# A change to a kernel

A Trainium2 kernel in Tile. Each change is traced through the code before it is run; then its result is given, and at the end why.

## The inputs

From the reference program:

~~~python
D_MODEL = 1024
BATCH = 1
SEQ = 256
DEPTH = 2
GRID_W = 64
CTX_LEN = 256
HEAD_DIM = 64
ATTN_WIDTH = D_MODEL // 2
RET_WIDTH = D_MODEL // 4
POOL_WIDTH = D_MODEL // 4
ATTN_Q_HEADS = ATTN_WIDTH // HEAD_DIM
ATTN_KV_HEADS = 2
ATTN_GROUP = ATTN_Q_HEADS // ATTN_KV_HEADS
KV_WIDTH = ATTN_KV_HEADS * HEAD_DIM
RET_HEADS = RET_WIDTH // HEAD_DIM
POOL_WINDOWS = (2, 4, 8, 16)
POOL_GROUP = POOL_WIDTH // len(POOL_WINDOWS)
MIX_WIDTH = ATTN_WIDTH + RET_WIDTH + POOL_WIDTH
IN_WIDTH = ATTN_WIDTH + 2 * KV_WIDTH + 4 * RET_WIDTH + POOL_WIDTH
Q_BLOCK = 128
RET_CHUNK = 128
ROPE_THETA = 10000.0
D_FF = ((8 * D_MODEL // 3 + 127) // 128) * 128
N_EXPERTS = 8
TOP_K = 2
N_DENSE = (DEPTH + 1) // 2
N_MOE = DEPTH // 2
NORM_EPS = 1e-6
kernel_name = 'hybrid_attn_retention_pool_moe_dit'
_drawn_inputs = setup_inputs
def setup_inputs(seed: int = 0) -> dict:
    key = jax.random.key(seed)
    ks = jax.random.split(key, 26)
    nrm = lambda k, shape, s: jax.random.normal(k, shape, jnp.float32) * s
    base_gamma = 1.0 - 2.0 ** (-5.0 - jnp.arange(RET_HEADS, dtype=jnp.float32))
    base_logit = jnp.log(base_gamma) - jnp.log1p(-base_gamma)
    return {
        'x': nrm(ks[0], (BATCH, SEQ, D_MODEL), 1.0),
        'c': nrm(ks[1], (BATCH, D_MODEL), 1.0),
        'ctx': nrm(ks[2], (BATCH, CTX_LEN, D_MODEL), 1.0),
        'c_ctx': nrm(ks[3], (D_MODEL,), 1.0),
        'w_mod': nrm(ks[4], (DEPTH, D_MODEL, 6 * D_MODEL), 0.5 * D_MODEL ** -0.5),
        'b_mod': nrm(ks[5], (DEPTH, 6 * D_MODEL), 0.02),
        'norm_pre_mix': 1.0 + nrm(ks[6], (DEPTH, D_MODEL), 0.05),
        'norm_post_mix': 1.0 + nrm(ks[7], (DEPTH, D_MODEL), 0.05),
        'norm_pre_ffn': 1.0 + nrm(ks[8], (DEPTH, D_MODEL), 0.05),
        'norm_post_ffn': 1.0 + nrm(ks[9], (DEPTH, D_MODEL), 0.05),
        'w_in': nrm(ks[10], (DEPTH, D_MODEL, IN_WIDTH), D_MODEL ** -0.5),
        'w_out': nrm(ks[11], (DEPTH, MIX_WIDTH, D_MODEL), MIX_WIDTH ** -0.5),
        'q_norm': 1.0 + nrm(ks[12], (DEPTH, HEAD_DIM), 0.05),
        'k_norm': 1.0 + nrm(ks[13], (DEPTH, HEAD_DIM), 0.05),
        'ret_decay_logit': jnp.broadcast_to(base_logit, (DEPTH, 2, RET_HEADS)) + nrm(ks[14], (DEPTH, 2, RET_HEADS), 0.1),
        'pool_w': nrm(ks[15], (DEPTH, len(POOL_WINDOWS), POOL_GROUP, POOL_GROUP), POOL_GROUP ** -0.5),
        'pool_scale': 1.0 + nrm(ks[16], (DEPTH, POOL_WIDTH), 0.05),
        'ffn_w1': nrm(ks[17], (N_DENSE, D_MODEL, D_FF), D_MODEL ** -0.5),
        'ffn_w3': nrm(ks[18], (N_DENSE, D_MODEL, D_FF), D_MODEL ** -0.5),
        'ffn_w2': nrm(ks[19], (N_DENSE, D_FF, D_MODEL), D_FF ** -0.5),
        'moe_router': nrm(ks[20], (N_MOE, D_MODEL, N_EXPERTS), D_MODEL ** -0.5),
        'moe_w1': nrm(ks[21], (N_MOE, N_EXPERTS, D_MODEL, D_FF), D_MODEL ** -0.5),
        'moe_w3': nrm(ks[22], (N_MOE, N_EXPERTS, D_MODEL, D_FF), D_MODEL ** -0.5),
        'moe_w2': nrm(ks[23], (N_MOE, N_EXPERTS, D_FF, D_MODEL), D_FF ** -0.5),
    }
def setup_inputs(seed=0):
    import zlib
    import numpy as np
    out = dict(_drawn_inputs(seed))
    spreads = {}
    factors = {'q_norm': 7.82, 'k_norm': 8.0}
    for name, (base, spread) in spreads.items():
        noise = np.random.default_rng([zlib.crc32(name.encode()), seed]).standard_normal(out[name].shape)
        drawn = base * np.exp(spread * noise) if base else spread * noise
        out[name] = __import__('jax').numpy.asarray(drawn.astype(out[name].dtype))
    for name, factor in factors.items():
        out[name] = (out[name] * factor).astype(out[name].dtype)
    return out
~~~

## The kernel

This version passes the check below. Parts that the changes do not touch are left out, as marked.

~~~python
import math
from contextlib import ExitStack
from itertools import chain
import numpy as np
import concourse.bass as bass
import concourse.tile as tile
from concourse import mybir
F32 = mybir.dt.float32
F32R = mybir.dt.float32r
I32 = mybir.dt.int32
AF = mybir.ActivationFunctionType
OP = mybir.AluOpType
DVE, ACT, PE = mybir.EngineType.DVE, mybir.EngineType.Activation, mybir.EngineType.PE
AX = mybir.AxisListType
PSUM = bass.MemoryType.PSUM
DRAM = bass.MemoryType.DRAM
D = 1024
KB = 8
SEQ = 256
FF = 2816
FB = 22
NE = 8
EPS = 1e-6
WINDOWS = (2, 4, 8, 16)
SLOTS = (128, 160, 128, 128, 128, 64, 64, 64)
RUNS = ((0,), (2,), (3,), (4,), (7,), (1, 6), (5,))
SCRATCH = 4096
RING2, RING3 = 3, 6
MA = 3
NFILL, SPL, FILLS = 2, 4, (1, 1)
SPIN0, SPIN1, SPIN2 = 15, 5, 2
LENT = {11: "few64"}
C_ID, C_TRI, C_IOTA, C_I8, C_CAP, C_COS, C_SIN, C_END = np.cumsum([0, 128, 128, 256, 8, 8, 128, 128]).tolist()
def shape_constants():
    c = np.zeros((128, C_END), np.float32)
    c[:, C_ID:C_ID + 128] = np.eye(128)
    c[:, C_TRI:C_TRI + 128] = np.triu(np.ones((128, 128)), 1)
    c[:, C_IOTA:C_IOTA + 256] = np.arange(256)
    c[:, C_I8:C_I8 + 8] = np.arange(8)
    c[:, C_CAP:C_CAP + 8] = SLOTS
    n = 16
    inv = (np.float32(10000.0) ** (-np.arange(n, dtype=np.float32) / n)).astype(np.float32)
    t = np.arange(SEQ)
    pos = np.stack([t // 64, t % 64], 1).astype(np.float32)
    ang = (pos[:, :, None] * inv).astype(np.float32).astype(np.float64)
    cos = np.stack([np.cos(ang), np.cos(ang)], 2).reshape(2, 128, 64)
    sin = np.stack([-np.sin(ang), np.sin(ang)], 2).reshape(2, 128, 64)
    for i in range(2):
        c[:, C_COS + 64 * i:C_COS + 64 * i + 64] = cos[i]
        c[:, C_SIN + 64 * i:C_SIN + 64 * i + 64] = sin[i]
    dist = (np.arange(384)[None, :] - 128 - np.arange(128)[:, None]).astype(np.float32)
    pool = np.zeros((4, SEQ, SEQ))
    for g, w in enumerate(WINDOWS):
        lo = np.clip(t - w // 2, 0, SEQ)
        hi = np.clip(t + w // 2, 0, SEQ)
        m = t[:, None]
        pool[g] = ((m >= lo) & (m < hi)) / (hi - lo) - (m == t)
    pool = pool.reshape(4, 2, 128, SEQ).transpose(2, 1, 0, 3).reshape(128, 2 * 4 * SEQ)
    return c, dist, np.ascontiguousarray(pool.astype(np.float32))
def finish(steps):
    for _ in steps:
        pass
def weave(main, side, ratio):
    due = 0.0
    for _ in main:
        due += ratio
        while due >= 1:
            due -= 1
            next(side, None)
class Net:
    def __init__(self, tc, I, out, dbg=None):
        self.tc, self.nc, self.I, self.out, self.dbg = tc, tc.nc, I, out, dbg or {}
    def dump(self, name, ap):
        if name in self.dbg:
            self.nc.gpsimd.dma_start(self.dbg[name], ap)
    def latest(self, *engines):
        done = self.nc.cur_bb.bb.instructions
        return [next(i for i in reversed(done) if i.engine == e) for e in engines]
    def behind(self, instructions):
        es = ExitStack()
        for i in instructions:
            es.enter_context(self.tc.issue_after(i))
        return es
    def mm(self):
        return self.ps.tile([128, 512], F32, name="mm", tag="mm", bufs=4)
    def at(self):
        return self.ps.tile([128, 512], F32, name="at", tag="at", bufs=self.nat)
    def md(self):
        return self.ps.tile([128, 512], F32, name="md", tag="md", bufs=1)
    def four(self):
        return [self.at(), self.at(), self.at(), self.md()]
    def s4(self, shape, name, dt=F32):
        return self.tmp.tile(shape, dt, name=name, tag="s4", bufs=5)
    def s2(self, shape, name, dt=F32):
        return self.tmp.tile(shape, dt, name=name, tag="s2", bufs=5)
    def junk(self):
        return self.tmp.tile([128, D], F32, name="junk", tag="junk", bufs=1)
    def features(self):
        return [self.tmp.tile([128, KB, 512], F32R, name=i, tag=i, bufs=1) for i in ("hh", "hl")]
    def rsqrt(self, y, x, pool, scale=1.0):
        v = self.nc.vector
        w = x.shape[-1]
        t = pool.tile([128, w], F32, name="rsq_t", tag="rsq_t", bufs=4)
        q = pool.tile([128, w], F32, name="rsq_q", tag="rsq_q", bufs=4)
        v.tensor_scalar(y.bitcast(I32), x.bitcast(I32), -0.5, float(0x5F3759DF), op0=OP.mult, op1=OP.add)
        v.tensor_mul(t, y, y)
        v.scalar_tensor_tensor(t, t, -3 / 16 * scale, x, op0=OP.mult, op1=OP.mult)
        v.scalar_tensor_tensor(y, t, 9 / 16 * scale, y, op0=OP.add, op1=OP.mult)
        v.tensor_mul(t, y, y)
        v.scalar_tensor_tensor(t, t, 64 / 9 / scale ** 2, x, op0=OP.mult, op1=OP.mult)
        v.scalar_tensor_tensor(q, t, -10 / 3, t, op0=OP.add, op1=OP.mult)
        v.scalar_tensor_tensor(y, q, 5.0, y, op0=OP.add, op1=OP.mult)
    def split(self, hi, lo, x):
        self.nc.scalar.activation(hi, x, AF.Copy)
        self.nc.vector.tensor_sub(lo, x, hi.bitcast(F32))
    def wload(self, src, a, n):
        tag = self.lent.pop(0) if self.lent else None
        if tag:
            t = self.work.tile([128, 2048], F32, name="w", tag=tag, bufs=MA if tag == "acts" else 1)
        else:
            r = self.rings[self.turn % len(self.rings)]
            self.turn += 1
            t = r.tile([128, 2048], F32, name="w", tag="w")
        self.nc.sync.dma_start(t, src)
        return t.rearrange("p (a n) -> p a n", a=a)
    def wsplit(self, x, place=None):
        a, n = x.shape[1], x.shape[2]
        if place is None:
            self.hturn += 1
            p = self.hls[self.hturn % len(self.hls)]
            place = [p.tile([128, 1024], F32R, name=i, tag=i) for i in ("wh", "wl")]
        h, l = place
        hv = h.rearrange("p (a n) -> p a n", a=a)
        lv = l.rearrange("p (a n) -> p a n", a=a)
        self.split(hv, lv, x)
        return hv, lv
    def block(self, src, n, k):
        return self.wload(src[k * n // 2048], 2048 // n, n)
    def units(self, src, n, back=False, pace=0, ahead=None, place=lambda k: None, order=None):
        a = 2048 // n
        for k in order or range(0, KB, a):
            w = ahead or self.block(src, n, k)
            ahead = None
            js = list(range(0, a, a // 2))
            if back and k + a == KB:
                js.reverse()
            for j in js:
                yield k + j, a // 2, self.wsplit(w[:, j:j + a // 2], place(k + j))
            self.fill(pace)
    def product(self, units, outs, op, tail):
        units = iter(units)
        total = KB
        done, held = 0, []
        first = True
        for k0, nk, w in units:
            if len(held) == 0 and total - done > tail * nk:
                for k in range(nk):
                    for t in outs:
                        op(outs[t], t, k0 + k, w[0][:, k], w[1][:, k], first, False)
                    first = False
                yield
# ... lines 162 to 164 left out
        n = sum(h[1] for h in held)
        for t in outs:
            i = 0
            for k0, nk, w in held:
                for k in range(nk):
                    i += 1
                    op(outs[t], t, k0 + k, w[0][:, k], w[1][:, k], first and i == 1, i == n)
            yield
    def mm3(self, out, a, b, start, stop):
        mm = self.nc.tensor.matmul
        mm(out, lhsT=a[0], rhs=b[0], start=start, stop=False)
        mm(out, lhsT=a[0], rhs=b[1], start=False, stop=False)
        mm(out, lhsT=a[1], rhs=b[0], start=False, stop=stop)
    def spin(self, p, n, w):
        for _ in range(n):
            self.nc.tensor.matmul(p[:, :w], lhsT=self.ident, rhs=self.cst[:, :w], start=True, stop=True)
    def setup(self):
        nc, tc, I = self.nc, self.tc, self.I
        k = self.const
        def con(shape, name, dt=F32):
            return k.tile(shape, dt, name=name)
        tmp_ = tc.tile_pool(name="tmp", bufs=1, reuse_waits="tile")
        tmp = tmp_.__enter__()
        cvec = tmp.tile([16, 128], F32, name="cvec")
# ... lines 189 to 195 left out
        rows = tmp.tile([52, 128], F32, name="rows")
# ... lines 197 to 207 left out
        cs = tmp.tile([16, 128], F32, name="cs")
# ... lines 209 to 231 left out
        self.gscr = self.scr.tile([2, 2, 2, D], F32, name="gscr")
    def decays(self):
        nc, I = self.nc, self.I
        con = lambda shape, name: self.const.tile(shape, F32, name=name)
# ... lines 236 to 238 left out
        na, u, s, s2, r_ = (tmp.tile([128, 16], F32, name=f"dec{i}", bufs=1) for i in range(5))
# ... lines 240 to 257 left out
    def source(self, i):
        src = self.I["x"] if i < 2 else self.I["ctx"]
        return src[(i % 2) * 128:(i % 2) * 128 + 128]
    def mod_group(self, l, g, ms=(), split=0):
        nc, I = self.nc, self.I
        tile_ = lambda name: self.tmp.tile([128, 512], F32, name=name, tag="mod", bufs=2)
# ... lines 264 to 307 left out
        def col(i, j0):
            dst = self.modc[l][i]
            nc.vector.tensor_copy(dst.rearrange("p m (j f) -> p f j m", j=2), tv[:, :, j0:j0 + 2, 0:2])
        def scale(i, gain):
            s = self.modc[l][i]
            f = self.fcol[:, gain:gain + 8]
            for m in range(2):
                nc.vector.scalar_tensor_tensor(s[:, m], s[:, m], 1.0, f, op0=OP.add, op1=OP.mult)
# ... lines 316 to 330 left out
    def fill(self, n=1):
        for _ in range(n):
            next(self.filler, None)
    def gate_tile(self, l, g, m):
        t = self.s4([128, D], "gate")
        s = self.gscr[l, g, m]
        self.nc.gpsimd.dma_start(t, bass.AP(tensor=s.tensor, offset=s.offset, ap=[[0, 128], [1, D]]))
        return t
    def rstd(self, src, junk, n=D):
        nc = self.nc
        w = len(src)
        ss = self.small.tile([128, w, 2], F32, name="ss", tag="ss", bufs=6)
        for i, pieces in enumerate(src):
            for j, x in enumerate(pieces):
                nc.scalar.activation(junk[i][:, :x.shape[-1]], x, AF.Square, accum_out=ss[:, i, j:j + 1])
        return self.scale(ss if len(src[0]) == 2 else ss[:, :, 0:1], n)
    def scale(self, ss, n, r=None):
        nc = self.nc
        w = ss.shape[1]
        ms = self.small.tile([128, w], F32, name="ms", tag="ms", bufs=6)
        if ss.shape[2] == 2:
            nc.vector.scalar_tensor_tensor(ms, ss[:, :, 0], n * EPS, ss[:, :, 1], op0=OP.add, op1=OP.add)
        else:
            nc.vector.tensor_scalar(ms, ss[:, :, 0], n * EPS, None, op0=OP.add)
        if r is None:
            r = self.small.tile([128, w], F32, name="rstd", tag="rstd", bufs=6)
        self.rsqrt(r, ms, self.small, n ** 0.5)
        return r
    def begin(self, xin, hh, hl, wq):
        nc, v = self.nc, self.nc.vector
        A, B = self.modc[0][:2]
# ... lines 362 to 367 left out
        for q in range(4):
# ... lines 369 to 390 left out
            for b, t in enumerate(tr):
# ... lines 392 to 396 left out
                for m in range(2):
# ... lines 398 to 400 left out
                    else:
                        v.tensor_scalar(h[:, c], t[:, c], A[:, m, k:k + 1], B[:, m, k:k + 1], op0=OP.mult, op1=OP.add)
                self.split(hh[:, k], hl[:, k], h)
            yield
    def table_tiles(self):
        T = lambda name, *shape: self.tmp.tile([128, *shape], F32, name=name)
        return ([T(f"gain{l}", 2, 64) for l in range(2)],
                [T(f"rope{l}", 2, 2, 2, 64) for l in range(2)],
                [T(name, 384) for name in ("dist", "rf", "rb")])
    def tables(self):
        nc, v, I = self.nc, self.nc.vector, self.I
# ... lines 412 to 423 left out
        for gain, rope in zip(self.gain, self.rope):
            v.tensor_scalar(gain[:, 0], gain[:, 0], 0.125, None, op0=OP.mult)
            for i in range(2):
                for t in range(2):
# ... lines 428 to 430 left out
                    for h in range(2):
                        v.tensor_mul(r5[:, :, h], sinv[:, t, :, h], g5[:, :, 1 - h])
        v.tensor_scalar(rf, dist, 0.0, None, op0=OP.max)
        v.tensor_scalar(rb, dist, -1.0, 0.0, op0=OP.mult, op1=OP.max)
    def prenorm(self, l, which, m, hh, hl):
        nc = self.nc
        A, B = self.modc[l][which], self.modc[l][which + 1]
# ... lines 438 to 443 left out
        for k0 in range(0, KB, 2):
# ... lines 445 to 451 left out
            for k in range(2):
# ... lines 453 to 455 left out
                else:
                    nc.vector.tensor_scalar(h[:, k], p[:, 256 * k:256 * k + 256], a, b, op0=OP.mult, op1=OP.add)
            self.split(hh[:, k0:k0 + 2, c], hl[:, k0:k0 + 2, c], h)
    def postnorm(self, l, which, tiles, src, g):
        nc = self.nc
# ... lines 461 to 472 left out
    def mixer(self, l, pool, xin=None):
        nc, I = self.nc, self.I
        v = nc.vector
        need = l == 0
        QT = (0, 1, 2, 3) if need else (0, 1)
        QN = 128 * len(QT)
        rate = 2 if need else 1
        hh, hl = self.features() if need else self.fh
        s4, s2 = self.s4, self.s2
        sl = lambda shape, name, dt=F32: pool.tile(shape, dt, name=name, tag="sl", bufs=4)
# ... lines 483 to 486 left out
        ahead = self.tc.tile_pool(name=f"early{l}", bufs=1, side="right", reuse_waits="tile")
        early = ahead.__enter__()
        def tok(cols, n, tiles, evac, ahead=None, tail=1):
            out = {t: self.mm() for t in tiles}
            def op(o, t, k, wh, wl, start, stop):
                s = slice(t * 128, t * 128 + 128)
                self.mm3(o[:, :n], (hh[:, k, s], hl[:, k, s]), (wh, wl), start, stop)
            yield from self.product(self.units(I["w_in"][l, cols // 256:(cols + n) // 256], n, pace=rate * 512 // n, ahead=ahead), out, op, tail)
            for t in tiles:
                evac(t, out[t])
        qk = {}
        def ev_q(t, p):
            if t not in qk:
                qk[t] = sl([128, 10, 64], "qk")
            nc.scalar.activation(qk[t][:, 0:8].rearrange("p h d -> p (h d)"), p, AF.Copy)
        vt = pool.tile([128, 4, 128], F32, name="vt")
        def ev_kv(t, p):
            if t not in qk:
                qk[t] = sl([128, 10, 64], "qk")
            nc.scalar.activation(qk[t][:, 8:10].rearrange("p h d -> p (h d)"), p[:, 0:128], AF.Copy)
            nc.scalar.activation(vt[:, t], p[:, 128:256], AF.Copy)
        qT = early.tile([128, 8, QN], F32R, name="qT")
        kT = early.tile([128, 2, 2, 512], F32R, name="kT")
        def prep(t):
# ... lines 511 to 515 left out
            ss = self.small.tile([128, 10], F32, name="qss", tag="qss")
            v.tensor_reduce(ss[:, :nh], sq[:, :nh], axis=AX.X, op=OP.add)
            v.tensor_scalar(ss[:, :nh], ss[:, :nh], 1.0 / 64, EPS, op0=OP.mult, op1=OP.add)
            r = self.small.tile([128, 10], F32, name="qr", tag="qr")
# ... lines 520 to 560 left out
        if xin is not None:
            more, self.filler = self.filler, iter(())
            ready = self.begin(xin, hh, hl, I["w_in"][l, 0:2])
            next(ready)
            load_tables = self.tables()
# ... lines 566 to 576 left out
        else:
            proj = tok(512, 256, (2, 3, 0, 1), ev_kv, self.ahead, KB)
            next(proj)
            next(proj)
            self.prenorm(l, 0, 0, hh, hl)
            finish(chain(proj, tok(0, 512, QT, ev_q)))
        self.dump(f"qT{l}", qT.bitcast(F32))
        self.dump(f"kT{l}", kT.bitcast(F32))
        mha, mla = (pool.tile([128, 4, QN], F32R, name=f"mixa{i}") for i in range(2))
        def attend():
# ... lines 587 to 589 left out
            for pr in range(4):
                kv = pr // 2
                pT = {}
                for h in (2 * pr, 2 * pr + 1):
# ... lines 594 to 596 left out
                    for t in QT:
# ... lines 598 to 603 left out
                        mx = self.small.tile([128, 1], F32, name="mx", tag="mx", bufs=4)
                        v.tensor_reduce(mx, sp[:, :n], axis=AX.X, op=OP.max, negate=True)
                        sm = self.small.tile([128, 1], F32, name="sm", tag="sm", bufs=4)
                        pe = s2([128, 512], "pe")
# ... lines 608 to 629 left out
        def project_qk():
            out = {b: self.mm() for b in range(4)}
            def op_qk(o, b, k, wh, wl, start, stop):
                n = QN if b < 2 else 512
                s = slice(b * 128, b * 128 + 128)
                self.mm3(o[:, :n], (wh[:, s], wl[:, s]), (hh[:, k, :n], hl[:, k, :n]), start, stop)
            yield from self.product(self.units(I["w_in"][l, 3:5], 512, pace=rate), out, op_qk, 1)
            qq, kk = self.features()
# ... lines 638 to 653 left out
        rv = sl([128, 4, 256], "rv")
        sg = sl([128, len(QT), 256], "sg")
        pp = sl([128, len(QT), 256], "pp")
        def ev_gp(t, p):
            nc.scalar.activation(sg[:, t], p[:, 0:256], AF.Copy)
            v.tensor_copy(pp[:, t], p[:, 256:512])
        def values():
            yield from tok(1280, 256, (0, 1, 2, 3), lambda t, p: nc.scalar.activation(rv[:, t], p[:, :256], AF.Copy))
            r3 = rv.rearrange("p t (h d) -> p (t h) d", d=64)
            mu = self.small.tile([128, 16], F32, name="mu", tag="mu", bufs=1)
            v.tensor_reduce(mu, r3, axis=AX.X, op=OP.add)
            v.tensor_scalar(mu, mu, 1.0 / 64, None, op0=OP.mult)
            v.tensor_tensor(r3, r3, mu[:, :, None].to_broadcast([128, 16, 64]), op=OP.subtract)
        def pool_tokens():
            band, ys = [], []
            for m in range(2):
                t = pool.tile([128, 4, 256], F32, name="band", tag="band", bufs=2)
                nc.sync.dma_start(t, I["band"][:, m * 1024:(m + 1) * 1024].rearrange("p (g t) -> p g t", g=4))
                band.append(t)
            wp = pool.tile([128, 2, 128], F32, name="wp")
# ... lines 674 to 695 left out
            mp.extend(pool.tile([128, 2, QN], F32R, name="mp", tag="band", bufs=2) for _ in range(2))
# ... lines 697 to 705 left out
        if need:
            res = self.es.enter_context(self.tc.tile_pool(name="res", bufs=1, side="right", reuse_waits="tile"))
            self.res_t = [res.tile([128, D], F32, name=f"res{i}") for i in range(2)]
            self.ctx_pool = self.tc.tile_pool(name="resc", bufs=1, side="right", reuse_waits="tile")
            res = self.ctx_pool.__enter__()
            self.res_t += [res.tile([128, D], F32, name=f"res{i}") for i in (2, 3)]
            for i in range(4):
                nc.gpsimd.dma_start(self.res_t[i], self.source(i))
        else:
            self.ctx_pool.__exit__(None, None, None)
            more = self.es.enter_context(self.tc.tile_pool(name="ring2", bufs=RING2, side="right", reuse_waits="tile"))
            self.rings = [self.ring] * 4 + [more] * RING2
            self.route = self.es.enter_context(self.tc.tile_pool(name="route", bufs=1, side="right", reuse_waits="tile"))
            self.router()
        def mixed(k, s):
            return (mha[:, k, s], mla[:, k, s]) if k < 4 else [t[:, k % 2, s] for t in (mr if k < 6 else mp)]
# ... lines 722 to 736 left out
        def retain():
            ro = sl([128, len(QT), 4, 64], "ro")
            pair = []
            for hd in range(4):
                dd = decay.pop(0)
                dx, dc = dd[:, 0], dd[:, 1]
                if hd < 3:
                    decay.append(decay_table(hd + 1))
                def win(d):
                    return bass.AP(tensor=d.tensor, offset=d.offset, ap=[list(d.ap[0]), [128, 2], [1, 256]])
                def scores(r, kt, q0, d):
                    sp = self.at()
                    for i, t in enumerate((kt + 1, kt)):
                        s = slice(t * 128, t * 128 + 128)
                        for j, q in enumerate((ret["qd"], ret["qz"])):
                            nc.tensor.matmul(sp[:, i * 256:i * 256 + 256], lhsT=ret["kp"][:, hd, s], rhs=q[:, hd, q0:q0 + 256],
                                             start=j == 0, stop=j == 1)
                    v.tensor_tensor(r, sp.rearrange("p (a q) -> p a q", a=2), win(d), op=OP.mult)
# ... lines 755 to 764 left out
                if hd % 2:
                    op = self.at()
                    for side in range(len(sides)):
                        n = len(sides[side])
                        for b in range(n):
                            for i, (h, x) in enumerate(pair):
# ... lines 771 to 782 left out
        def normed(p, ro, b):
            nq = len(QT)
            nt = nq * 2
            x = p[:, :QN].rearrange("p (t h d) -> p t h d", h=2, d=64)
# ... lines 787 to 789 left out
            var = self.small.tile([128, 8], F32, name="var", tag="var")
            v.tensor_reduce(var[:, :nt].rearrange("p (t h) -> p t h", h=2), sq[:, :nq], axis=AX.X, op=OP.add)
            v.tensor_scalar(var[:, :nt], var[:, :nt], 1.0 / 64, EPS, op0=OP.mult, op1=OP.add)
            rr = self.small.tile([128, 8], F32, name="rr", tag="rr")
# ... lines 794 to 805 left out
        order = (2, 3, 0, 1) if need else QT
        outs = {(t, i): self.mm() for t in order for i in range(1 if need else 2)}
        def op_out(o, to, k, wh, wl, start, stop):
            t, i = to
            s = slice(t * 128, t * 128 + 128)
            c = slice(0, 512) if need else slice(i * 512, i * 512 + 512)
            self.mm3(o, mixed(k, s), (wh[:, c], wl[:, c]), start, stop)
        w = I["w_out"][l]
        if need:
            side = self.product(self.units(w[0:2], 512, back=True, pace=1), outs, op_out, 1)
        else:
            side = self.product(self.units(w, 1024, pace=1, order=(0, 2, 6, 4)), outs, op_out, 2)
        weave(retain(), side, 0.75 if need else 1.5)
        finish(side)
        if need:
            more = {(t, 1): o for t, o in zip(order, self.four())}
            outs.update(more)
            u = self.units(w[2:4], 512, pace=1,
                           place=lambda k: [sl([128, 1024], "wx", F32R) for _ in range(2)] if k >= 4 else None)
            finish(self.product(u, more, op_out, 4))
        g = {}
        if need:
            post = lambda t: self.postnorm(l, 0, (t,), [[outs[t, 0], outs[t, 1]]], g)
            for t in order[:2]:
                post(t)
            self.rest = lambda: [post(t) for t in order[2:]]
        else:
            self.logits([[outs[t, 0], outs[t, 1]] for t in order])
    def router(self):
        nc, v = self.nc, self.nc.vector
        A, B = self.modc[1][2], self.modc[1][3]
        early = lambda shape, name: self.route.tile(shape, F32, name=name)
# ... lines 838 to 853 left out
    def product_router(self, src):
        nc = self.nc
        xT = self.tmp.tile([128, KB, 256], F32, name="xT", tag="hh", bufs=1)
# ... lines 857 to 875 left out
    def logits0(self):
        self.l0 = self.small.tile([128, 2, NE], F32, name="l0", bufs=1)
        self.nc.vector.tensor_copy(self.l0, self.product_router(self.res_t))
    def logits(self, outs):
        nc, v = self.nc, self.nc.vector
        res, l0 = self.res_t[:2], self.l0
        gate = self.gate_tile(1, 0, 0)
        pn = [self.s4([128, D], "pn") for _ in outs]
        halves = [(t, half, slice(half * 512, half * 512 + 512)) for t in range(2) for half in range(2)]
        ss = self.small.tile([128, 2, 2], F32, name="ss", tag="ss", bufs=6)
        for t, half, c in halves:
            nc.scalar.activation(self.junk()[:, :512], outs[t][half], AF.Square, accum_out=ss[:, t, half:half + 1])
            v.tensor_mul(pn[t][:, c], outs[t][half], gate[:, c])
        r = self.scale(ss, D)
        f = self.product_router(pn)
        ss = self.small.tile([128, 2, 2], F32, name="ss", tag="ss", bufs=6)
# ... lines 892 to 897 left out
        for t in range(2):
            v.scalar_tensor_tensor(self.lgt[:, t], l0[:, t], self.rs[:, t:t + 1], self.bias, op0=OP.mult, op1=OP.add)
    def up(self, h, hh, hl, c):
        o, (wh, wl) = h
        for k in range(KB):
            self.mm3(o[:, c], (wh[:, k], wl[:, k]), (hh[:, k, c], hl[:, k, c]), k == 0, k == KB - 1)
    def dense(self, pool):
        nc, I = self.nc, self.I
        v = nc.vector
        hh, hl = self.features()
        acc = [pool.tile([128, D], F32, name=f"acc{t}") for t in range(4)]
        fb = 0
        for part, nb in enumerate((6, 6, 6, 4)):
            ah = pool.tile([128, 6, 512], F32R, name="ah", tag="ah", bufs=1)
            al = pool.tile([128, 6, 512], F32R, name="al", tag="al", bufs=1)
            for b0 in range(0, nb, 2):
# ... lines 914 to 916 left out
                if fb + b0 == 0:
                    self.prenorm(0, 2, 1, hh, hl)
                    parts.append(split(1))
                    with self.behind(self.latest(DVE, ACT)):
# ... lines 921 to 926 left out
                else:
                    steps = None
                    for m in (1, 0):
                        if m == 0:
                            self.prenorm(0, 2, m, hh, hl)
                        for b in blocks:
                            for h in b:
                                self.up(h, hh, hl, slice(256 * m, 256 * m + 256))
                for b in range(2):
                    if steps:
                        for h, c in steps[2 * b:2 * b + 2]:
                            self.up(h, hh, hl, c)
                    (h1, _), (h3, _) = blocks[b]
                    g = self.s2([128, 512], "g")
# ... lines 941 to 972 left out
        g = {m: self.gate_tile(0, 1, m) for m in (1, 0)}
        self.fh = hh, hl = self.features()
        self.ahead = self.block(I["w_in"][1, 2:3], 256, 0)
        for m in (1, 0):
            for t in (2 * m, 2 * m + 1):
                self.postnorm(0, 1, (t,), [[acc[t][:, 0:512], acc[t][:, 512:]]], g)
            if m:
                self.prenorm(1, 0, m, hh, hl)
                self.fill(NFILL)
    def experts(self, pool):
        nc, I = self.nc, self.I
        v = nc.vector
        sm = lambda shape, name, dt=F32: pool.tile(shape, dt, name=name)
        cst = self.cst
        i8 = cst[:, C_I8:C_I8 + 8]
        onesr = pool.tile([128, 128], F32R, name="onesr", tag="G", bufs=1)
        tri = pool.tile([128, 128], F32R, name="tri", tag="GT", bufs=1)
        v.tensor_copy(onesr, self.ones)
        v.tensor_copy(tri, cst[:, C_TRI:C_TRI + 128])
        A, B = self.modc[1][2], self.modc[1][3]
# ... lines 993 to 996 left out
        many = [128, 2, NE, NE]
        beat = sm([128, 2, NE, 2 * NE], "beat")
        this, other = lg[:, :, :, None].to_broadcast(many), lg[:, :, None].to_broadcast(many)
# ... lines 1000 to 1007 left out
        idle = self.at()
        self.spin(idle, SPIN1, 512)
        p = self.at()
        for t in range(2):
            for s in range(t + 1):
                nc.tensor.matmul(p[:, t * 8:t * 8 + 8], lhsT=tri if s == t else onesr, rhs=sel[:, s],
                                 start=s == 0, stop=s == t)
        for s in range(2):
            nc.tensor.matmul(p[:, 16:24], lhsT=onesr, rhs=sel[:, s], start=s == 0, stop=s == 1)
        self.spin(idle, SPIN2, 512)
        w0 = sm([128, 2], "w0")
        v.tensor_mul(w0, rs, sel[:, :, 0].bitcast(F32))
        before = sm([128, 3, NE], "before")
        v.tensor_copy(before, p[:, :24].rearrange("p (t e) -> p t e", t=3))
        cnt = before[:, 2]
        accs = pool.tile([128, 2, D], F32, name="macc", tag="hT", bufs=1)
        pieces = [accs[:, t, c:c + 512] for t in range(2) for c in (0, 512)]
        iota = cst[:, C_IOTA:C_IOTA + 256]
        def places(name, base, n, rk, w, bufs):
            P = pool.tile([128, 2, 128], F32, name=name, tag=name, bufs=bufs)
            for t in range(2):
                v.tensor_scalar(P[:, t].rearrange("p (a s) -> p a s", s=n),
                                iota[:, None, base:base + n].to_broadcast([128, 128 // n, n]), rk(t), w(t) if w else None,
                                op0=OP.is_equal, **(dict(op1=OP.mult) if w else {}))
            return P
        def gather(base, n, rk, w):
            P = places("P", base, n, rk, w, 1)
            if n < 128:
                few = pool.tile([128, 4, 8 * n], F32, name="few", tag=f"few{n}", bufs=1)
                xs = few[:, 0].rearrange("p (k s) -> p k s", s=n)
            else:
                xh = pool.tile([128, KB, 128], F32R, name="xh", tag="xh", bufs=1)
                xl = pool.tile([128, KB, 128], F32R, name="xl", tag="xl", bufs=1)
            for q in range(2):
                p = self.at()
                for k in range(4):
                    d = (4 * q + k) * 128
                    for t in range(2):
                        nc.tensor.matmul(p[:, k * 128:k * 128 + n], lhsT=res[t][:, d:d + 128], rhs=P[:, t, :n],
                                         start=t == 0, stop=t == 1)
                xg = xs[:, 4 * q:4 * q + 4] if n < 128 else pool.tile([128, 4, 128], F32, name="xg", tag="xg", bufs=1)
                for k in range(4):
                    kk = 4 * q + k
                    a, b = A[:, 0, kk:kk + 1], B[:, 0, kk:kk + 1]
                    if q:
                        nc.scalar.activation(xg[:, k, :n], p[:, k * 128:k * 128 + n], AF.Identity, scale=a, bias=b)
                    else:
                        v.tensor_scalar(xg[:, k, :n], p[:, k * 128:k * 128 + n], a, b, op0=OP.mult, op1=OP.add)
                s = slice(4 * q, 4 * q + 4)
                if n == 128:
                    self.split(xh[:, s], xl[:, s], xg)
            return (xh, xl) if n == 128 else (xs, few)
        def act(n, h1, h3, w, before, few):
            nb = w // 128
            c = w if n == 128 else max(128, w * n // 128)
            r = w * n // c
            s1 = pool.tile([128, 512], F32, name="mg", tag="mg", bufs=2)
# ... lines 1065 to 1069 left out
            if n == 128:
                a = before[-1][2] if len(before) % 2 else pool.tile([128, 4, 512], F32R, name="ma2", tag="acts", bufs=MA)
                o = a[:, 2 * (len(before) % 2):][:, :2]
                self.split(o[:, 0, :w], o[:, 1, :w], p[:, :w])
                o = o.rearrange("p i (b s) -> p i b s", s=128)
                return o[:, 0], o[:, 1], a
            g = few[:, 1 + len(before) // 2, 4 * n * (len(before) % 2):][:, :4 * n]
            nc.scalar.activation(g[:, :nb * n].rearrange("p (j i s) -> p i j s", i=c // 128, s=n),
                                 p[:, :nb * n].rearrange("p (i j s) -> p i j s", i=c // 128, s=n), AF.Copy)
            return (g.rearrange("p (b s) -> p b s", s=n),)
        def up(w1, w3, xs, ns):
            aT = [[] for _ in xs]
            late = []
            for c0 in range(0, FF, 512):
# ... lines 1084 to 1091 left out
                for i, w in enumerate((w1, w3)):
                    for k0, nk, t, us in self.units2(w, c0, n, 128 in ns):
                        for x, h, m in zip(xs, hs, ns):
                            if m < 128:
                                c = max(128, n * m // 128)
                                for k in range(k0, k0 + nk):
                                    for j in range(n // c):
# ... lines 1099 to 1109 left out
                        late = ()
                late = (dst.append(act(m, h1, h3, n, dst, x[1])) for m, x, (h1, h3), dst, n in zip(ns, xs, hs, aT, [n] * len(ns)))
                if c0 + n == FF:
                    finish(late)
# ... lines 1114 to 1134 left out
        def combine(base, n, rk, gt_, y, first, last=False):
            sums = []
            p = self.at()
            G = places("G", base, n, rk, None, 1)
# ... lines 1139 to 1142 left out
            GT = pool.tile([128, 256], F32R, name="GT", tag="GT", bufs=1)
            nc.scalar.activation(GT, p[:, :256], AF.Copy)
            gcol = pool.tile([128, 1], F32, name="gcol", tag="gcol", bufs=2)
# ... lines 1146 to 1151 left out
            ys = pool.tile([128, 4, 512], F32R, name="ys", tag="acts", bufs=MA)
# ... lines 1153 to 1157 left out
            for t in range(2):
                for half in range(2):
                    o = sums[2 * t + half] if last else self.at()
                    r = slice(0, 128) if n == 128 else slice(64 * half, 64 * half + 64)
                    for i, x in enumerate(parts[half % len(parts)]):
                        nc.tensor.matmul(o, lhsT=GT[r, t * 128:(t + 1) * 128], rhs=x[r], start=i == 0 and not last, stop=i == 1)
                    a = pieces[2 * t + half]
# ... lines 1165 to 1169 left out
        def weights(e, static):
            def at_(name):
                a = I[name]
                return a[e] if static else a[bass.ds(e, 1)].rearrange("o b p n -> (o b) p n")
            w1, w3, w2 = at_("moe_w1"), at_("moe_w3"), at_("moe_w2")
            return w1, w3, lambda f: w2[f // 2]
        def ready(pos, t):
            ns = [min(128, SLOTS[pos] - b) for b in range(0, SLOTS[pos], 128)]
            t[pos] = ns, []
            for i, n in enumerate(ns):
                if pos:
                    t[pos][1].append(gather(128 * i, n, lambda t: rankp[:, t, pos:pos + 1], lambda t: rs[:, t:t + 1]))
                else:
                    t[pos][1].append(gather(0, n, lambda t: before[:, t, 0:1], first_w))
                yield
        def last_gate():
            g = pool.tile([128, D], F32, name="fgate", tag="xh", bufs=1)
            s = self.gscr[1, 1, 0]
            nc.gpsimd.dma_start(g, bass.AP(tensor=s.tensor, offset=s.offset, ap=[[0, 128], [1, D]]))
            return g
        def output(outs, src, g):
            for t in range(2):
                ss = self.small.tile([128, 1, 2], F32, name="ss", tag="ss", bufs=6)
                for half in range(2):
                    c = slice(half * 512, half * 512 + 512)
                    junk = pool.tile([128, 512], F32, name="junk", tag="mg", bufs=2)
                    nc.scalar.activation(junk, src[2 * t + half], AF.Square, accum_out=ss[:, 0, half:half + 1])
                    v.tensor_mul(outs[2 * t + half], src[2 * t + half], g[:, c])
                r = self.scale(ss, D)
                for half in range(2):
                    c = slice(half * 512, half * 512 + 512)
                    v.scalar_tensor_tensor(outs[2 * t + half], outs[2 * t + half], r, res[t][:, c], op0=OP.mult, op1=OP.add)
                    nc.sync.dma_start(self.out[t * 128:(t + 1) * 128, c], outs[2 * t + half])
        first = True
        cur = {}
        first_w = lambda t: w0[:, t:t + 1]
        finish(ready(0, cur))
        with self.behind(self.latest(DVE, ACT)):
# ... lines 1208 to 1254 left out
            v.tensor_sub(over[:, :NE], cnt, capE)
            v.tensor_scalar(over[:, :NE], over[:, :NE], 0.0, None, op0=OP.max)
            v.tensor_reduce(over[:, NE:NE + 1], over[:, :NE], axis=AX.X, op=OP.max)
            overi = sm([128, NE + 1], "overi", I32)
            v.tensor_copy(overi, over)
            rest = sm([128, 2, NE], "rest")
            v.tensor_tensor(rest, rank, capE[:, None].to_broadcast([128, 2, NE]), op=OP.subtract)
        for i, run in enumerate(RUNS):
            if i == 1:
                n_over = nc.values_load(overi[0:1, NE:NE + 1], min_val=0, max_val=SEQ)
            if i == len(RUNS) - 1:
                fgate = last_gate()
            ups, w2s = [], []
            for pos in run:
                ns, xs = cur[pos]
                if pos == 0:
                    w1, w3, w2 = weights(0, True)
                else:
                    e = nc.values_load(orderi[0:1, pos:pos + 1], engines=[mybir.EngineType.SP], min_val=0, max_val=NE - 1)
                    w1, w3, w2 = weights(e, False)
                ups.append(up(w1, w3, xs, ns))
                w2s.append(w2)
            nxt = {}
            side = chain(*(ready(pos, nxt) for pos in (RUNS[i + 1] if i + 1 < len(RUNS) else ())))
            hold = self.behind([] if i else routed)
            for c, aTs in enumerate(zip(*ups)):
                if c > 0:
                    next(side, None)
                else:
                    hold.close()
            finish(side)
            *_, yss = zip(*(down(w2, aT, cur[pos][0]) for pos, aT, w2 in zip(run, aTs, w2s)))
            for pos, ys in zip(run, yss):
                for b, (n, y) in enumerate(zip(cur[pos][0], ys)):
                    sums = combine(128 * b, n, lambda t: rankp[:, t, pos:pos + 1], lambda t: gatep[:, t, pos:pos + 1], y, first,
                                   i == len(RUNS) - 1)
                    first = False
            cur = nxt
        outs = pool.tile([128, 4, 512], F32, name="outs", tag="few64", bufs=1)
        outs = [outs[:, i] for i in range(4)]
        output(outs, sums, fgate)
        for a, o in zip(pieces, sums):
            nc.scalar.activation(a, o, AF.Copy)
        with self.tc.If(n_over > 0):
            with self.tc.For_i(0, NE, 1) as e:
                n_e = nc.values_load(overi[0:1, bass.ds(e, 1)], min_val=0, max_val=SEQ)
                for base in (0, 128):
                    with self.tc.If(n_e > base):
                        col = pool.tile([128, 2, 2, 1], F32, name="col", tag="col", bufs=1)
                        nc.sync.dma_start(col[:, 0], rest[:, :, bass.ds(e, 1)])
                        nc.sync.dma_start(col[:, 1], gate[:, :, bass.ds(e, 1)])
                        w1, w3, w2 = weights(e, False)
                        rk = lambda t: col[:, 0, t]
                        for aT in up(w1, w3, [gather(base, 128, rk, lambda t: rs[:, t:t + 1])], [128]):
                            pass
                        for y, in down(w2, aT, [128]):
                            pass
                        combine(base, 128, rk, lambda t: col[:, 1, t], y, False)
            output(outs, pieces, last_gate())
    def units2(self, w, c0, n, split):
        a = 2048 // n
        for k in range(0, KB, a):
            t = self.wload(w[c0 // 256 + k // a], a, n)
            yield k, a, t, [self.wsplit(t[:, j:j + a // 2]) for j in range(0, a, a // 2)] if split else None
    def run(self, upto=9):
        tc, nc = self.tc, self.nc
        with ExitStack() as es:
            self.es = es
            def pools(es, **bufs):
                p = lambda n, **a: es.enter_context(tc.tile_pool(name=f"{n}_{part}", reuse_waits="tile", **a))
                for n, b in bufs.items():
                    setattr(self, n, p(n, bufs=b, space=PSUM) if n == "ps" else p(n, bufs=b))
            self.const = es.enter_context(tc.tile_pool(name="const", bufs=1))
            self.small = es.enter_context(tc.tile_pool(name="small", bufs=2))
            self.ring = es.enter_context(tc.tile_pool(name="ring", bufs=4))
            self.rings, self.turn, self.lent = [self.ring], 0, []
            self.scr = es.enter_context(tc.tile_pool(name="scr", bufs=1, space=DRAM))
            self.nat, part = 3, "setup"
            with ExitStack() as trunk:
                pools(trunk, ps=1, hl=3, tmp=1)
                self.hls, self.hturn = [self.hl], 0
                self.setup()
                part = "mix0"
                with ExitStack() as ph:
                    pools(ph, work=1)
                    xin = []
                    for i in range(4):
                        t = self.s4([128, D], "xin")
                        nc.sync.dma_start(t, self.source(i))
                        xin.append(t)
                    self.filler = chain(*(self.mod_group(l, g) for l, g in ((0, 1), (0, 2))))
                    self.mixer(0, self.work, xin)
                    self.fill(99)
                for i in range(4):
                    self.dump(f"x0_{i}", self.res_t[i])
                if upto < 1:
                    return
                part = "dense"
                with ExitStack() as ph:
                    pools(ph, hx=1, work=1)
                    self.hls = [self.hl] * 3 + [self.hx]
                    self.filler = chain(self.mod_group(1, 0, (0, 1), KB), self.mod_group(1, 1, (0,), KB), self.mod_group(1, 2, (0,), SPL))
                    self.dense(self.work)
                for i in range(4):
                    self.dump(f"y0_{i}", self.res_t[i])
                if upto < 2:
                    return
                part = "mix1"
                with ExitStack() as ph:
                    pools(ph, work=1)
                    self.hls = [self.hl]
                    self.mixer(1, self.work)
                    self.fill(99)
                for i in range(2):
                    self.dump(f"x1_{i}", self.res_t[i])
                if upto < 3:
                    return
            self.nat, part = 4, "moe"
            pools(es, ps=1, hl=4, work=1)
            self.hls = [self.hl]
            more = es.enter_context(tc.tile_pool(name="ring3", bufs=RING3, side="right", reuse_waits="tile"))
            n = self.turn % len(self.rings)
            self.rings, self.turn = self.rings[n:] + self.rings[:n] + [more] * RING3, 0
            self.lent = [LENT.get(i) for i in range(max(LENT) + 1)]
            self.experts(self.work)
_ONE = ("ffn_w1", "ffn_w3", "ffn_w2", "moe_router", "moe_w1", "moe_w3", "moe_w2", "x", "c", "ctx")
_INS = ("x", "c", "ctx", "c_ctx", "w_mod", "b_mod", "norm_pre_mix", "norm_post_mix", "norm_pre_ffn", "norm_post_ffn",
        "w_in", "w_out", "q_norm", "k_norm", "ret_decay_logit", "pool_w", "pool_scale", "ffn_w1", "ffn_w3", "ffn_w2",
        "moe_router", "moe_w1", "moe_w3", "moe_w2")
def blocks(w, *widths):
    out, c = [], 0
    for n in widths:
        a = 2048 // n
        x = w[..., c:c + n].reshape(*w.shape[:-2], -1, a, 128, n)
        out.append(np.moveaxis(x, -3, -2).reshape(*w.shape[:-2], -1, 128, 2048))
        c += n
    return np.concatenate(out, -3)
def packed(name, a):
    if name == "w_in":
        return blocks(a, 512, 256, 512, 256, 512)
    if name == "w_out":
        return np.stack([blocks(a[0], 512, 512), blocks(a[1], 1024)])
    if name == "w_mod":
        first = blocks(a[0, :, :2 * D], *[256] * 8).reshape(2, 4, 128, 2048)[::-1].swapaxes(0, 1).reshape(8, 128, 2048)
        rest = blocks(a, 2048, 2048, 2048).reshape(2, 3, 8, 128, 2048)
        return np.stack([np.stack([first, *rest[0, 1:]]), rest[1]])
    if name in ("moe_w1", "moe_w3"):
        return blocks(a, *[512] * 5, 256)
    if name in ("ffn_w1", "ffn_w3"):
        return blocks(a, *[256] * 11)
    if name in ("moe_w2", "ffn_w2"):
        return blocks(a, 1024)
    return a
def host_arrays(inputs):
    arrays = {}
    for name in _INS:
        a = np.asarray(inputs[name])
        if name in _ONE:
            a = a.reshape(a.shape[1:])
        arrays[name] = np.ascontiguousarray(packed(name, a))
    arrays["cst"], arrays["dist"], arrays["band"] = shape_constants()
    return arrays
def kernel(**inputs):
# ... lines 1418 to 1420 left out
    arrays, I = {}, {}
    for name, a in host_arrays(inputs).items():
        arrays[f"in_{name}_dram"] = a
        I[name] = nc.dram_tensor(f"in_{name}_dram", a.shape, mybir.dt.from_np(a.dtype), kind="ExternalInput").ap()
    out = nc.dram_tensor("out_0_dram", (SEQ, D), F32, kind="ExternalOutput").ap()
# ... lines 1426 to 1430 left out
~~~

## The check

Each version is built for the chip and then run in the instruction-level simulator with its race detector on. The run must end, and the outputs must be finite and agree with the reference within bounds. A version can fail by a data race, a semaphore race, a deadlock, NaN or inf, wrong values, a read of memory that it has not written, or a refusal by the build. The simulator fills memory that was never written with NaN and refuses most reads of bytes that still belong to an earlier tile. Tile gives a tile its slot at its first write; tiles of one tag take their slots in the order in which the code first writes them, while other ready work may be reordered; a deadlock over slots is found when the kernel is built.

## Change 1, to the kernel above

~~~diff
--- before.py
+++ after.py
@@ -22,14 +22,13 @@
 NE = 8
 EPS = 1e-6
 WINDOWS = (2, 4, 8, 16)
-SLOTS = (128, 160, 128, 128, 128, 64, 64, 64)
-RUNS = ((0,), (2,), (3,), (4,), (7,), (1, 6), (5,))
+SLOTS = (64, 160, 128, 128, 64, 64, 64, 64)
+RUNS = ((0,), (2,), (4,), (3,), (5,), (1, 6), (7,))
 SCRATCH = 4096
 RING2, RING3 = 3, 6
 MA = 3
 NFILL, SPL, FILLS = 2, 4, (1, 1)
 SPIN0, SPIN1, SPIN2 = 15, 5, 2
-LENT = {11: "few64"}
 C_ID, C_TRI, C_IOTA, C_I8, C_CAP, C_COS, C_SIN, C_END = np.cumsum([0, 128, 128, 256, 8, 8, 128, 128]).tolist()
 def shape_constants():
     c = np.zeros((128, C_END), np.float32)
@@ -114,13 +113,9 @@
         self.nc.scalar.activation(hi, x, AF.Copy)
         self.nc.vector.tensor_sub(lo, x, hi.bitcast(F32))
     def wload(self, src, a, n):
-        tag = self.lent.pop(0) if self.lent else None
-        if tag:
-            t = self.work.tile([128, 2048], F32, name="w", tag=tag, bufs=MA if tag == "acts" else 1)
-        else:
-            r = self.rings[self.turn % len(self.rings)]
-            self.turn += 1
-            t = r.tile([128, 2048], F32, name="w", tag="w")
+        r = self.rings[self.turn % len(self.rings)]
+        self.turn += 1
+        t = r.tile([128, 2048], F32, name="w", tag="w")
         self.nc.sync.dma_start(t, src)
         return t.rearrange("p (a n) -> p a n", a=a)
     def wsplit(self, x, place=None):
@@ -1033,7 +1028,7 @@
         def gather(base, n, rk, w):
             P = places("P", base, n, rk, w, 1)
             if n < 128:
-                few = pool.tile([128, 4, 8 * n], F32, name="few", tag=f"few{n}", bufs=1)
+                few = pool.tile([128, 4, 8 * n], F32, name="few", tag=f"few{n}", bufs=1 + n // 64)
                 xs = few[:, 0].rearrange("p (k s) -> p k s", s=n)
             else:
                 xh = pool.tile([128, KB, 128], F32R, name="xh", tag="xh", bufs=1)
@@ -1290,7 +1285,7 @@
                                    i == len(RUNS) - 1)
                     first = False
             cur = nxt
-        outs = pool.tile([128, 4, 512], F32, name="outs", tag="few64", bufs=1)
+        outs = pool.tile([128, 4, 512], F32, name="outs", tag="few64", bufs=2)
         outs = [outs[:, i] for i in range(4)]
         output(outs, sums, fgate)
         for a, o in zip(pieces, sums):
@@ -1327,7 +1322,7 @@
             self.const = es.enter_context(tc.tile_pool(name="const", bufs=1))
             self.small = es.enter_context(tc.tile_pool(name="small", bufs=2))
             self.ring = es.enter_context(tc.tile_pool(name="ring", bufs=4))
-            self.rings, self.turn, self.lent = [self.ring], 0, []
+            self.rings, self.turn = [self.ring], 0
             self.scr = es.enter_context(tc.tile_pool(name="scr", bufs=1, space=DRAM))
             self.nat, part = 3, "setup"
             with ExitStack() as trunk:
@@ -1370,12 +1365,11 @@
                 if upto < 3:
                     return
             self.nat, part = 4, "moe"
-            pools(es, ps=1, hl=4, work=1)
+            pools(es, ps=1, hl=3, work=1)
             self.hls = [self.hl]
             more = es.enter_context(tc.tile_pool(name="ring3", bufs=RING3, side="right", reuse_waits="tile"))
             n = self.turn % len(self.rings)
             self.rings, self.turn = self.rings[n:] + self.rings[:n] + [more] * RING3, 0
-            self.lent = [LENT.get(i) for i in range(max(LENT) + 1)]
             self.experts(self.work)
 _ONE = ("ffn_w1", "ffn_w3", "ffn_w2", "moe_router", "moe_w1", "moe_w3", "moe_w2", "x", "c", "ctx")
 _INS = ("x", "c", "ctx", "c_ctx", "w_mod", "b_mod", "norm_pre_mix", "norm_post_mix", "norm_pre_ffn", "norm_post_ffn",
~~~

### Trace

1. The diff, hunk by hunk.
 - `SLOTS` becomes (64, 160, 128, 128, 64, 64, 64, 64): positions 0 and 4 drop from 128 to 64. `RUNS` becomes ((0,), (2,), (4,), (3,), (5,), (1, 6), (7,)). `LENT` goes. The row `c[:, C_CAP:C_CAP + 8] = SLOTS` follows.
 - `wload`: the branch with `self.lent` goes. Every weight load takes a tile of tag "w" from the rings.
 - `gather`: tags "few64" and "few32" get `bufs=1 + n // 64`.
 - `outs`: tag "few64", `bufs=2`.
 - `run`: the `self.lent` initialisations go, and the moe `hl` pool falls from 4 buffers to 3.

2. Names. `self.lent` was read in `wload`, set in `run` and filled from `LENT`. All three are removed, and no other printed line uses either name. `MA` still serves "acts". No printed reader is left without its definition.

3. Do the buffer counts of one tag agree? For n=64, 1 + 64//64 = 2, and `outs` says 2. For n=32 (position 1: 160 - 128), 1 + 32//64 = 1. Both tags are asked for consistently.

4. Space. A "few64" tile is 4*512*4 = 8192 bytes per partition, and `outs` is the same 4*512*4 = 8192. The lent tile was 2048*4 = 8192, so slot size is unchanged. A second slot adds 8192. One `hl` buffer holds "wh" and "wl", 1024*4 each, so dropping one frees 8192. The sum for the moe phase is unchanged.

5. Is every position still run once? The runs list 0, 2, 4, 3, 5, 1, 6, 7: all eight. `cur` is filled by `ready(pos, nxt)` for `RUNS[i + 1]`, and position 0 by `finish(ready(0, cur))`. Each `cur[pos]` is set before its run reads it.

6. Slots of "few64", by hand with slots A and B.
 - Before run 0, position 0 writes A.
 - Run 0 gathers position 2 (128), which uses "xh" and "xl".
 - Run 1 (position 2) gathers position 4 into B.
 - Run 2 (position 4) gathers position 3, which uses "xh".
 - Run 3 (position 3) gathers position 5 into A; position 0's last reads lie in run 0.
 - Run 4 (position 5) gathers position 1 ("xh", then "few32") and position 6 into B; position 4 ended in run 2.
 - Run 5 (positions 1 and 6) gathers position 7 into A; position 5 ended in run 4.
 - Run 6 is position 7. Afterwards `outs` takes B, whose position 6 ended in run 5.
 
 Each reuse waits only on reads that stand earlier in the code, in a run already written out. There is no cycle.

7. "xh", one slot: positions 2, 3, 1, then `fgate`. Position 3 is gathered during run 2, after run 1's `up` has read position 2. Position 1 is gathered in run 4, after run 3. `fgate = last_gate()` is taken at i == 6, after run 5 has read position 1. `fgate` is 1024*4 bytes and "xh" is 8*128*4 bytes, so the size holds. Closed by the order of `RUNS`.

8. Does position 0 at 64 columns meet code that only handled 128? `gather` gives `few[:, 0]`, 512 columns as 8 by 64, and the evacuations write `xs[:, 4q + k, :64]`: q=0 on VectorE, q=1 on ScalarE, both reading PSUM and writing SBUF. The matmul operand `P[:, t, :64]` is written over 128 columns by `places`, with `128 // 64 = 2` copies. In `act` there are six chunks (c0 = 0, 512, ..., 2560). `1 + len(before) // 2` runs 1, 1, 2, 2, 3, 3, inside the 4 rows, and `4 * n * (len(before) % 2)` is 0 or 256, inside 512. The last chunk is w=256, nb=2, so it writes 128 columns. Every index fits.

9. Static weights with ns=[64]: `weights(0, True)` gives `a[0]`; `units2(..., 128 in ns)` yields `None` in place of splits, so the F32 ring tile is used directly, as for the other 64-column positions. Parts of `up` and `down` are left out, but nothing printed there depends on the position.

10. The first `combine` now has n=64 with `first` true. The matmuls use `r = slice(64 * half, 64 * half + 64)` with `start=i == 0 and not last`, so `o` is a fresh sum with `start` on its first matmul. What is then written to `a` is in left-out lines 1165 to 1169; the printed caller passes `first` separately from `n`, and `o` has the same [128, 512] shape either way. Nothing printed mixes the two.

11. Run 6, position 7, is the last combine with n=64. The last run before the change, position 5, was also 64, so `sums` has the same shapes and `output(outs, sums, fgate)` reads the same things.

12. Can three `hl` buffers block? `units2` builds two pairs before it yields (a=4, steps of 2; for n=256, a=8, steps of 4). Two of three are held while the matmuls of that unit read them, and the next unit's first pair may fill the third. Its second pair waits on PE reads already written. `down` is partly left out, so how many pairs it keeps is not shown. The same `hl=3` serves the trunk.

13. Rings: load 11 now takes a ring slot and later loads shift by one place. The list still has 7 + 6 = 13 entries. A reuse waits on an earlier load's readers; with 13 tiles of 8192 bytes rotating in code order nothing waits on a later tile.

14. Smaller capacity: could tokens be lost? `over = max(cnt - capE, 0)` and `rest = rank - capE` use the row built from `SLOTS` (the lines that reorder it are left out). Beyond 64, `n_over > 0` enters the loop over experts with bases 0 and 128. The largest possible remainder, 256 - 64 = 192, is covered by 256. A smaller capacity makes `rest` larger, not smaller, so no token is gathered twice: the first pass matches iota 0 to 63 and the rest starts at 0 beyond. If it is entered, `outs` is rewritten from `pieces`, which hold the copied sums. Slower, yet the values agree.

15. `with self.behind(self.latest(DVE, ACT))` after position 0: the last VectorE instruction is now the q=0 `tensor_scalar`, and the last ScalarE one the q=1 activation, instead of the splits. Both are earlier in the code than what is queued behind them, so the edges point forward.

16. Weighing: no failure follows from the printed lines. The riskiest new access is `outs` on "few64", closed by step 6: slot B's last owner is position 6, finished in run 5. What remains uncertain is the unseen part of `down` with three `hl` buffers, and an overflow path that may be entered more often. The forecast is that the version passes.

Verdict before the run: it passes the check (chance of passing: 86 in 100).

### Result

The version passed the check. It also gave the right result on a Trainium2 chip.

## Why change 1 passed

A near version deadlocked:

~~~text
DeadlockException: Deadlock detected!
Tile ma2_12650 (needed by I-12461, BassTileLoopBlock from kernel.py::1294) is waiting for a slot of tag 'acts' of pool 'work_moe' (bufs=5); only 1 of that tag's slots is held (by outs_12407), but this control-flow block can't start until as many are free as its body uses.
If the tiles on a line above must be live at the same time, raise bufs= for their tag or give some of them another tag.
  line 1420, in kernel: with tile.TileContext(nc) as tc:
~~~

From that version to this one:

~~~diff
--- before.py
+++ after.py
@@ -27,5 +27,5 @@
 SCRATCH = 4096
 RING2, RING3 = 3, 6
-MA = 5
+MA = 3
 NFILL, SPL, FILLS = 2, 4, (1, 1)
 SPIN0, SPIN1, SPIN2 = 15, 5, 2
@@ -1029,5 +1029,5 @@
             P = places("P", base, n, rk, w, 1)
             if n < 128:
-                few = pool.tile([128, 4, 8 * n], F32, name="few", **(dict(tag="acts", bufs=MA) if n == 64 else dict(tag="few32", bufs=1)))
+                few = pool.tile([128, 4, 8 * n], F32, name="few", tag=f"few{n}", bufs=1 + n // 64)
                 xs = few[:, 0].rearrange("p (k s) -> p k s", s=n)
             else:
@@ -1286,5 +1286,5 @@
                     first = False
             cur = nxt
-        outs = pool.tile([128, 4, 512], F32, name="outs", tag="acts", bufs=MA)
+        outs = pool.tile([128, 4, 512], F32, name="outs", tag="few64", bufs=2)
         outs = [outs[:, i] for i in range(4)]
         output(outs, sums, fgate)
~~~

The place most likely to break is `outs` beside the overflow loop. `outs` is written before the loop by `output(outs, sums, fgate)`, and written again after it by `output(outs, pieces, last_gate())`. Its slot is therefore held across `with self.tc.For_i(0, NE, 1) as e:`.

The near version put `outs` on tag "acts". The loop body also asks for "acts": `up` makes "ma2" there, and `combine` makes `ys` there. The message says one slot of five is held by `outs_12407`, and that the control-flow block cannot start until as many slots are free as its body uses. Four were free. That the body needs all five is inferred; the message prints no count. `outs` can only be freed after the loop and the loop waits for `outs`, so no program was built and nothing reached a chip.

Here the line `outs = pool.tile([128, 4, 512], F32, name="outs", tag="few64", bufs=2)` keeps `outs` off the tag. The loop body calls `gather(base, 128, ...)`, which takes "xh" and "xl"; only `n < 128` takes a "few" tag. The body thus needs no "few64" slot. The kernel before the change had `outs` on "few64" too. The deciding rule comes from the message.

The trace in hindsight. The forecast was right. Step 6 came nearest: it put `outs` on a slot whose earlier owners had finished. Step 14 noticed that `outs` is rewritten from `pieces` after the loop, yet no step asked which tags the loop body needs while `outs` is held, so the main risk was passed over. Steps 10 and 12 rested partly on left-out lines of `combine` and `down`. The build and run settle the doubt over three `hl` buffers. Whether the overflow loop was entered is not shown.

To carry over. When a tile is moved to another pool tag, check whether it is used both before and after a control-flow block, and whether that block's body makes tiles of the same tag, since in the near version the block could not start until as many slots of that tag were free as its body uses.
